# A change to a kernel

A Trainium2 kernel in raw Bass. Each change is traced through the code before it is run; then its result is given, and at the end why.

## The inputs

From the reference program:

~~~python
D_MODEL = 1024
BATCH = 1
SEQ = 256
DEPTH = 1
SSD_D_INNER = 1024
SSD_HEAD_DIM = 64
SSD_HEADS = SSD_D_INNER // SSD_HEAD_DIM
SSD_GROUPS = 2
SSD_STATE = 128
SSD_CONV = 4
SSD_CHUNK = 128
SSD_CONV_DIM = SSD_D_INNER + 2 * SSD_GROUPS * SSD_STATE
ATTN_HEAD_DIM = 128
ATTN_HEADS_PER_GROUP = 4
DILATED_GROUPS = ((128, 1), (512, 4), (2048, 16))
ATTN_HEADS = ATTN_HEADS_PER_GROUP * len(DILATED_GROUPS)
ATTN_WIDTH = ATTN_HEADS * ATTN_HEAD_DIM
ATTN_OUT_WIDTH = ATTN_HEADS_PER_GROUP * ATTN_HEAD_DIM
POOL_WINDOWS = (2, 4, 8, 16)
POOL_WIDTH = 1024
POOL_GROUP_WIDTH = POOL_WIDTH // len(POOL_WINDOWS)
N_BRANCHES = 3
D_FF = 4 * D_MODEL
EPS = 1e-6
IN_SIZES = (SSD_D_INNER, SSD_CONV_DIM, SSD_HEADS, ATTN_WIDTH, ATTN_WIDTH, ATTN_WIDTH, POOL_WIDTH, N_BRANCHES * D_MODEL)
IN_WIDTH = SSD_D_INNER + SSD_CONV_DIM + SSD_HEADS + 3 * ATTN_WIDTH + POOL_WIDTH + N_BRANCHES * D_MODEL
DEPTH_2 = 2
HEAD_DIM = 64
A_Q_HEADS = 8
A_KV_HEADS = 2
WINDOW = 128
N_BUCKETS = 32
def setup_inputs(seed=0):
    out = dict(first_inputs(seed))
    for name, value in second_inputs(seed + 1).items():
        if name != "x":
            out[name + "_2"] = value
    return out
def setup_inputs(seed=0):
    import zlib
    import numpy as np
    out = dict(_drawn_inputs(seed))
    spreads = {}
    factors = {'conv_b': 8.0,
     'd_skip': 6.009,
     'ssd_norm_w': 3.493,
     'q_norm_w': 7.292,
     'k_norm_w': 6.938,
     'pool_scale': 3.257,
     'rel_bias_2': 3.86,
     'norm_mix_w_2': 5.2,
     'norm_ffn_w_2': 6.277,
     'final_norm_w_2': 25.036,
     'attn_sinks_2': 48.611,
     'dn_norm_w_2': 8.0,
     'lru_conv_b_2': 39.894,
     'lru_gate_a_b_2': 200.0,
     'lru_gate_x_b_2': 64.0,
     'moe_router_b_2': 28.536}
    for name, (base, spread) in spreads.items():
        noise = np.random.default_rng([zlib.crc32(name.encode()), seed]).standard_normal(out[name].shape)
        drawn = base * np.exp(spread * noise) if base else spread * noise
        out[name] = jnp.asarray(drawn.astype(out[name].dtype))
    for name, factor in factors.items():
        out[name] = (out[name] * factor).astype(out[name].dtype)
    return out
~~~

## The kernel

This version passes the check below. Parts that the changes do not touch are left out, as marked.

~~~python
import math
from contextlib import ExitStack
import numpy as np
import concourse.bass as bass
from concourse import mybir
P = 128
F32 = mybir.dt.float32
F32R = mybir.dt.float32r
ACT = mybir.ActivationFunctionType
ALU = mybir.AluOpType
AX = mybir.AxisListType
D = 1024
S = 256
KT = D // P
TT = S // P
NEG = -1.0e30
# ... lines 17 to 23 left out
EXPERTS = 8
ROUNDS = TT * EXPERTS
# ... lines 26 to 35 left out
def constant_columns():
# ... lines 37 to 39 left out
    parts = {
# ... lines 41 to 47 left out
        "causal_neg": np.where(k <= m, 0.0, NEG),
        "causal64_neg": np.where((k <= m) & block, 0.0, NEG),
        "eps": np.full((P, 1), EPS),
# ... lines 51 to 56 stand in the diff
        if w == 1:
            parts["level1"] = -1.0 * (same & (m % 2 == 1) & (k % 2 == 0))
        else:
            parts[f"level{w}"] = same & (k % (2 * w) >= w) & (m % (2 * w) < w)
    for g, w in enumerate(POOL_WINDOWS):
# ... lines 62 to 106 left out
LATER_STAGES = ("ff1", "ff2", "ffn", "ffn_down", "cd_xy", "cd_y", "cd_sc", "cd_out")
# ... lines 108 to 110 left out
class Plan:
# ... lines 112 to 117 left out
    def add(self, name, chunks):
        self.stage[name] = (len(self.chunks), self.steps)
        for pieces, kt, n, steps in chunks:
            self.steps += steps
            per = PART // n
            first = len(self.parts)
            if name in SPLIT_STAGES:
                self.parts += [(len(self.chunks), k, min(k + per, kt)) for k in range(0, kt, per)]
            self.parts_of.append(range(first, len(self.parts)))
            self.chunks.append((pieces, kt, n, self.steps))
# ... lines 128 to 142 left out
    def down(name, a, rows, steps=1):
# ... lines 144 to 177 left out
    both = []
# ... lines 179 to 202 left out
    def __call__(self, ins, sem=None):
        sem = sem or self.step
# ... lines 205 to 207 left out
    def settle(self):
        self.eng.wait_ge(*self.last)
# ... lines 210 to 214 left out
SRAW, SX, SZ, SXC, SXX, SXD, SB, SST, SCB = 4096, 7296, 10368, 12416, 14464, 16512, 17536, 17792, 18816
SE, SMASK = 6144, 19416
FH, FT, FP = 2048, 13312, 15360
XN, EG, EH, ES, ESEL, ELAST, EROW, EY, MO, FROW = 10240, 12288, 13312, 14336, 15360, 15616, 15872, 16128, 17152, 18176
EROWS = (9216, 11264)
GATE1, GATE2, GATE_LAST, LAST_AT, LAST_TMP = 400, 402, 404, 406, 408
# ... lines 221 to 230 left out
LOUT, LRAW, LX, LY, LB, LR, LI, LA = 0, 3072, 5248, 7296, 9344, 12416, 14464, 16512
LOW_SC = 4224
LH = LOUT
# ... lines 234 to 242 left out
UNITS = 6
HALVES = 2 * RING + 1
SLAB = 3072
SLAB_PART = SLAB // 2
SUMS_AT = {2: 5, 4: 1}
def build(nc, w, consts_dram, const_at, out, scratch):
    with ExitStack() as ctx:
        def sb(name, *shape):
            return ctx.enter_context(nc.sbuf_tensor(name, [P, *shape], F32))
        sems = {}
        def sem(name):
            if name not in sems:
                sems[name] = ctx.enter_context(nc.semaphore(name))
            return sems[name]
# ... lines 257 to 260 left out
        gain = sb("gain", D)
        shift = sb("shift", 2, 2 * KT)
# ... lines 263 to 265 left out
        router = sb("router", KT, EXPERTS)
        small = sb("small", 640)
        rounds = ctx.enter_context(nc.sbuf_tensor("rounds", [P, 3 + 2 * TT], mybir.dt.int32))
        slot_of = sb("slot_of", TT, ROUNDS + 1)
        h_low = ctx.enter_context(nc.sbuf_tensor("h_low", [P, KT, S], F32R))
        with ExitStack() as early:
            part_high = early.enter_context(nc.sbuf_tensor("part_high", [P, HIGHS, PART], F32R))
            slab, ada, arena_t, ring, hT = (
                early.enter_context(nc.sbuf_tensor(name, [P, *shape], F32))
# ... lines 275 to 277 left out
        with ExitStack() as rounded:
            _, arena_split, ring_low, h_high = (
                rounded.enter_context(nc.sbuf_tensor(name, [P, *shape], F32R))
# ... lines 281 to 286 left out
        def split_sb(name, *shape):
            return ctx.enter_context(nc.sbuf_tensor(name, [P, *shape], F32R))
        HALF = SLOT // 2
        w_high, w_low = split_sb("w_high", 3, HALF), split_sb("w_low", 2, HALF)
        tokens_hl = split_sb("tokens_hl", 2, KT, P)
# ... lines 292 to 294 left out
        ps = ctx.enter_context(nc.psum_tensor("ps", [P, 8, 512], F32))
        A = alloc_views(arena_t)
        slab_a = A(SLAB_AT, 3, 2 * D)
        slab_b = slab[:].rearrange("p a n -> p (a n)").rearrange("p (a n) -> p a n", n=D)
        TABLES = {"pool": ("pool_first0", "dist00", POOL_AT), "dist": ("dist00", "bucket_line", DIST_AT)}
        def con(name):
            o, n = const_at[name]
            return consts[:, o:o + n]
        def table(name):
            first, _, at = TABLES[name[:4]]
# ... lines 305 to 317 left out
        ident, ones = con("ident"), con("ones")
        plan = make_plan(w)
        slopes = alibi_slopes(HEADS)
        SPREAD = {"dt_bias": (0, 16), "a_log": (16, 16), "d_skip": (32, 16), "attn_sinks_2": (48, 8),
                  "dn_a_log_2": (56, 8), "dn_dt_bias_2": (64, 8), "moe_router_b_2": (72, 8)}
        def spr(name):
            o, n = SPREAD[name]
            return spread[:, o:o + n]
        ssd_ident16, ssd_causal16 = (arena_t[:, SMASK + 64 * i:SMASK + 64 * i + 64].bitcast(mybir.dt.bfloat16)
                                     for i in range(2))
# ... lines 328 to 338 stand in the diff
        def cd_tile(x_, k):
            return cd_tiles(x_, k, k + 1)
# ... lines 341 to 346 left out
        lin_done = sem("lin_done")
# ... lines 348 to 352 left out
        def lin0(name):
            return plan.stage[name][1]
# ... lines 355 to 375 left out
        def _(sp):
# ... lines 377 to 389 left out
            for i, (pieces, kt, n, _) in enumerate(plan.chunks):
# ... lines 391 to 403 left out
                for name, stage in (("dist", "v"), ("pool", "pool_mix")):
                    if i == plan.stage[stage][0]:
                        first, end, at = TABLES[name]
# ... lines 407 to 412 left out
                if i == plan.stage["qkv_b"][0]:
                    skew = bass.AP(tensor=scratch.tensor, offset=127, ap=[[8 * 384 - 1, P], [384, 8], [1, 256]])
                    sp.wait_ge(lin_done, lin0("ff2") + 8)
                    sp.dma_start(A(T5_OFF, 8, 256), skew).then_inc(sem("bias_in"), 16)
                for off, src in pieces:
                    m = src.shape[1] * src.shape[2]
                    dst = ring[:, i % RING, off:off + m].rearrange("p (k n) -> p k n", n=src.shape[2])
                    sp.dma_start(dst, src).then_inc(w_landed[i % RING], 16)
# ... lines 421 to 430 left out
            def expert_weights(before, e, from_half=0):
                for m in range(from_half, E_STEPS):
                    sp.wait_ge(sem("low_ready"), e * E_STEPS + (before * E_STEPS + m - HALVES + 1))
                    expert_half(e, m)
            for m in range(2 * RING):
                if m % 2 == 0:
                    sp.wait_ge(lin_done, plan.chunks[len(plan.chunks) - RING + m // 2][3])
                expert_half(0, m)
            sp.wait_ge(sem("routed"), 1)
            expert_half(0, 2 * RING)
# ... lines 441 to 447 stand in the diff
                    expert_weights(EXPERTS, e)
            sp.end_ifs()
            for t in range(TT):
                for h in range(2):
                    sl = slice(h * 512, (h + 1) * 512)
                    sp.wait_ge(sem("x_final"), 2 * TT + 2 * t + h + 1)
                    sp.dma_start(out[0, t * P:(t + 1) * P, sl], A(EROWS[t], D)[:, sl]).then_inc(out_written, 16)
            sp.wait_ge(out_written, 16 * 2 * TT)
# ... lines 456 to 465 left out
        def _(pool):
            first = ada_w[0].rearrange("(p k) n -> p k n", p=P)
# ... lines 468 to 483 left out
            for u in range(1, UNITS):
                pool.wait_ge(sem("mod_summed"), 2 * u + 1)
# ... lines 486 to 491 left out
                for j in range(2 * KT):
# ... lines 493 to 495 left out
                    rows = ada_w[u // 2].rearrange("(p k) n -> p k n", p=P)[:, j // 2, c:c + SLAB_PART]
                    pool.dma_start(slab[:, j % 2, :], rows).then_inc(sem(f"slab_full{j % 2}"), 16)
                if u == 3:
# ... lines 499 to 503 left out
                    pool.wait_ge(sem("operand_ready"), OPERAND_READY["beta_decay"])
# ... lines 505 to 507 left out
                    for t in range(TT):
                        pool.wait_ge(sem("kv_copied"), 2 + t + 1)
                        nc.gpsimd.tensor_tensor(by_head(kdec[:, t, :]), by_head(kbg[:, t, :]), per_token(SEG + 16, t), ALU.mult
                                                ).then_inc(sem("kv_scaled"), 1)
# ... lines 512 to 524 stand in the diff
            G = nc.gpsimd
            def two(c):
                return small[:, c:c + 2]
            top = two(568), two(570)
            gate = two(GATE1), two(GATE2)
# ... lines 530 to 543 left out
            L.settle()
            L(G.tensor_tensor(two(LAST_AT), back[0], back[1], ALU.add))
            L.settle()
# ... lines 547 to 553 stand in the diff
            for j in range(2):
                L(G.tensor_tensor(gate[j], gate[j], in_last[j], ALU.subtract))
            L(G.tensor_tensor(two(GATE_LAST), in_last[0], in_last[1], ALU.add))
            pool.wait_ge(sem("pool_moved"), 16)
            pool.dma_start(A(EROW, TT * P), last_slots.rearrange("(a n) -> a n", a=1).broadcast_to([P, TT * P])
# ... lines 559 to 586 left out
        def _(pe):
# ... lines 588 to 592 left out
            def h_ready(u, t, k):
                pe.wait_ge(sem("h_odd" if k % 2 else "h_even"), (u - 1) * KT + 4 * t + k // 2 + 1)
# ... lines 595 to 699 left out
                                pe.wait_ge(sem("mod_taken"), unit + 2)
# ... lines 701 to 713 left out
                            mm.then_inc(sem("down_out"), 1)
# ... lines 715 to 726 left out
                mm.then_inc(sem("mod_summed"), 1)
# ... lines 728 to 732 left out
                mm.then_inc(sem("mod_summed"), 1)
# ... lines 734 to 738 left out
                mm.then_inc(sem("mod_summed"), 1)
# ... lines 740 to 743 left out
                mm.then_inc(sem("mod_summed"), 1)
            def turn_token(u, t):
                src = A(XN_OF[u], TT, D)
                pe.wait_ge(sem("x_scaled"), TT * u + t + 1)
                for k in range(KT):
                    mm = pe.transpose(ps[:, 4 * t + k % 2, (k // 2) * P:(k // 2 + 1) * P], src[:, t, k * P:(k + 1) * P],
                                      ident)
                mm.then_inc(sem("h_turned"), 1)
            def stay_awake(bank, n):
                for _ in range(n):
                    pe.matmul(ps[:, bank, :], ident, consts[:, 0:512], start=True, stop=True)
            def turn_first(t):
                pe.wait_ge(sem("x_scaled"), t + 1)
                for k in range(KT):
                    mm = pe.transpose(first_turned(t, k), A(XN_OF[0], TT, D)[:, t, k * P:(k + 1) * P], ident)
                mm.then_inc(sem("h_turned"), 1)
# ... lines 760 to 763 left out
                    pe.wait_ge(sem("mod_taken"), u + 2)
# ... lines 765 to 772 left out
            pe.wait_ge(sem("operand_ready"), OPERAND_READY["line_lhs"])
# ... lines 774 to 914 left out
            pe.wait_ge(sem("operand_ready"), OPERAND_READY["dtA"])
            pe.matmul(ps[:, 5, 0:32], con("until"), small[:, 32:64], start=True, stop=True)
            pe.matmul(ps[:, 5, 32:48], con("after"), dtA[:, 0, :], start=True, stop=True).then_inc(sem("product_done"), 1)
# ... lines 918 to 942 left out
                pe.wait_ge(sem("operand_ready"), OPERAND_READY[f"y_normed{t}"])
# ... lines 944 to 946 left out
                mm.then_inc(sem("product_done"), 1)
# ... lines 948 to 956 left out
            mm.then_inc(sem("product_done"), 1)
# ... lines 958 to 965 left out
            mm.then_inc(sem("product_done"), 1)
            token_part("z", 0, 3, z0)
            pe.wait_ge(sem("operand_ready"), OPERAND_READY["xs_taken"])
            token_part("z", 1, 0, z1)
            pe.wait_ge(sem("operand_ready"), OPERAND_READY["ssd_inputs"])
# ... lines 971 to 974 left out
            mm.then_inc(sem("product_done"), 1)
# ... lines 976 to 982 left out
            mm.then_inc(sem("product_done"), 1)
# ... lines 984 to 993 left out
                        pe.wait_ge(sem("operand_ready"), OPERAND_READY["yoff_out"])
# ... lines 995 to 1006 left out
                pe.wait_ge(sem("operand_ready"), OPERAND_READY[f"mix_done{t}"])
# ... lines 1008 to 1010 left out
                mm.then_inc(sem("product_done"), 1)
# ... lines 1012 to 1025 left out
                    pe.wait_ge(sem("gain_out"), 1)
# ... lines 1027 to 1045 left out
            pe.wait_ge(sem("gain_out"), 2)
# ... lines 1047 to 1114 left out
            pe.wait_ge(sem("operand_ready"), OPERAND_READY["dn_g"])
# ... lines 1116 to 1138 left out
                mm.then_inc(sem("product_done"), 1)
# ... lines 1140 to 1179 left out
            pe.wait_ge(sem("operand_ready"), OPERAND_READY["kb"])
# ... lines 1181 to 1309 left out
                        mm.then_inc(sem("down_out"), 1)
# ... lines 1311 to 1317 left out
                        pe.wait_ge(sem("gain_out"), 3)
# ... lines 1319 to 1323 left out
            def lru_product(at, g0):
                wt = A(at, KT, P)
                pe.wait_ge(sem("tables_in"), 64)
                for g in range(g0, g0 + 4):
                    if g >= 4:
                        pe.wait_ge(sem("lru_gate"), 2 * (g - 3))
                    else:
                        pe.wait_ge(sem("vector2"), 1 + g // 2)
# ... lines 1332 to 1335 left out
                    mm.then_inc(sem("product_done"), 1)
            for c in range(7):
# ... lines 1338 to 1343 left out
                if c == 1:
                    pe.wait_ge(sem("gain_out"), 4)
                name, first = (("cd_xy", 0), ("cd_y", 3), ("cd_sc", 4))[(c >= 3) + (c >= 4)]
                feature_chunk(name, c - first, 2 * (c % 2) if c else 6, first_of=None if c else 4)
# ... lines 1348 to 1366 stand in the diff
            pe.matmul(ps[:, 1, 8:16], con("until"), mask[:, 1, :], start=False, stop=True).then_inc(sem("routed"), 1)
            pe.matmul(ps[:, 7, 0:8], ones, mask[:, 0, :], start=True, stop=False)
            pe.matmul(ps[:, 7, 0:8], ones, mask[:, 1, :], start=False, stop=True).then_inc(sem("routed"), 1)
            xn, hidden = A(XN, TT, D), A(EH, 2, 512)
# ... lines 1371 to 1383 left out
            def number_tokens():
                for t in range(TT):
                    mm = pe.matmul(ps[:, 4, 0:1], select[:, t, :], con("token_number")[:, t:t + 1], start=(t == 0),
                                   stop=(t == TT - 1))
                mm.then_inc(sem("routed"), 1)
            def turn_fetched():
                for k in range(KT):
                    mm = pe.transpose(ps[:, k // 4, (k % 4) * P:(k % 4 + 1) * P], xn[:, 0, k * P:(k + 1) * P], ident)
# ... lines 1392 to 1398 stand in the diff
                def last_product(m, acts, k0):
                    high, low = (a.rearrange("p (k n) -> p k n", n=D) for a in half_of(m)[1:])
                    pe.wait_ge(sem("high_ready"), i * E_STEPS + (m + 1))
                    for h in range(2):
                        sl = slice(h * 512, (h + 1) * 512)
# ... lines 1404 to 1436 left out
                                pe.wait_ge(sem("tokens_low"), i * 2 + (half + 1))
# ... lines 1438 to 1456 left out
            pe.wait_ge(sem("tokens_low"), n_rounds * 2 + 2)
# ... lines 1458 to 1461 left out
                              start=True, stop=True).then_inc(sem("product_done"), 1)
        @block.scalar
        def _(act):
            L = Lane(act, sem("act_step"))
            eps = con("eps")
            def f(o, i, fn, s=None, **kw):
                L(nc.scalar.activation(o, i, fn, **kw), s)
            def copy(o, i, s=None):
                L(nc.scalar.copy(o, i), s)
# ... lines 1471 to 1476 left out
            def root_table():
                f(small[:, 630:631], eps, ACT.Sqrt)
            def half_squares(u, t, h):
                sl = slice(h * 512, (h + 1) * 512)
                ss, root = small[:, 626 + t:627 + t], small[:, 632 + t:633 + t]
                f(A(XN_OF[u], TT, D)[:, t, sl], x[:, t, sl], ACT.Square, accum_out=ss)
                L.settle()
                if h == 0:
                    f(root, ss, ACT.Identity, bias=eps, scale=1.0 / D)
                else:
                    f(root, ss, ACT.Sqrt, sem("norm_root"), bias=root, scale=1.0 / D)
                L.settle()
            def turned_odd(u, t, tiles=range(1, KT, 2)):
                dst = A(H_OF[u], KT, S) if u in H_OF else hT
                act.wait_ge(sem("h_turned"), TT * u + t + 1)
                for k in tiles:
                    f(dst[:, k, t * P:(t + 1) * P], ps[:, 4 * t + k % 2, (k // 2) * P:(k // 2 + 1) * P], ACT.Identity,
                      sem("h_odd"), scale=shift[:, u % 2, k:k + 1],
# ... lines 1495 to 1498 left out
            def norm_stage(u):
                root_table()
                act.wait_ge(sem("mod_taken"), u + 2)
                for t in range(TT):
                    for h in range(2):
                        if u not in H_OF and (t, h) == (1, 1):
                            turned_odd(u, 0)
                        act.wait_ge(sem("x_added"), 4 * (u - 1) + 2 * t + h + 1)
                        half_squares(u, t, h)
                if u in H_OF:
                    order = ((0, 1), (0, 3), (1, 1), 0, (1, 3), 1, (0, 5), (1, 5), 2, (0, 7), (1, 7), 3)
                    turned = 0
                    for step in order:
                        if step in range(4):
                            act.wait_ge(sem("h_odd"), (u - 1) * KT + turned)
                            act.wait_ge(sem("h_even"), (u - 1) * KT + 4 + step + 1)
                            h_high(u, step)
                        else:
                            turned_odd(u, step[0], step[1:])
                            turned += 1
                else:
                    turned_odd(u, 1)
                act.wait_ge(sem("mod_summed"), 2 * u + 3)
                copy(gain[:], ps[:, 2:4, :].rearrange("p a n -> p (a n)"), sem("gain_out"))
# ... lines 1523 to 1546 left out
                act.wait_ge(sem("mod_taken"), (r + 1) // 2)
# ... lines 1548 to 1570 left out
            act.wait_ge(sem("h_turned"), 2)
# ... lines 1572 to 1685 left out
            act.wait_ge(sem("product_done"), PRODUCT_DONE["acum_mm"])
# ... lines 1687 to 1710 left out
            act.wait_ge(sem("product_done"), PRODUCT_DONE["cb_mm"])
# ... lines 1712 to 1717 left out
            act.wait_ge(sem("product_done"), PRODUCT_DONE["state_mm"])
# ... lines 1719 to 1767 left out
                act.wait_ge(sem("product_done"), PRODUCT_DONE[f"y_turned{t}"])
# ... lines 1769 to 1780 left out
                act.wait_ge(sem("product_done"), PRODUCT_DONE[f"mix_turned{t}"])
# ... lines 1782 to 1834 left out
            def raw_copy(g):
                act.wait_ge(lin_done, lin0("qkv_b") + g + 1)
                copy(pair(raw, g)[:, :, 3:259], ps[:, g % 2, :].rearrange("p (a b) -> p a b", a=2), sem("ab_out1"))
# ... lines 1838 to 1887 left out
            act.wait_ge(sem("product_done"), PRODUCT_DONE["dn_gc"])
# ... lines 1889 to 1913 left out
            act.wait_ge(sem("product_done"), PRODUCT_DONE["dn_gcb"])
# ... lines 1915 to 1947 left out
                    act.wait_ge(sem("operand_ready"), OPERAND_READY[f"dn_oss{t}"])
# ... lines 1949 to 1981 left out
            def lru_sigmoid(name, ns):
                for n in ns:
                    act.wait_ge(sem("product_done"), PRODUCT_DONE[f"{name}{n // 2}"])
                    f(A(LR if name == "lru_a" else LI, KT, S)[:, n, :],
                      ps[:, 4 + n // 2, (n % 2) * S:(n % 2 + 1) * S], ACT.Sigmoid, sem("lru_gate"),
                      bias=col("lru_gate_a_b_2" if name == "lru_a" else "lru_gate_x_b_2", n))
# ... lines 1988 to 1990 left out
            for c in range(7):
# ... lines 1992 to 1994 left out
                if c == 4:
                    L.settle()
                    for n in range(KT):
                        f(A(LA, KT, S)[:, n, :], A(LR, KT, S)[:, n, :], ACT.Exp, sem("scalar2") if n == KT - 1 else None,
                          scale=small[:, 408 + n:409 + n])
# ... lines 2000 to 2009 left out
                    act.wait_ge(sem("vector2"), 3)
# ... lines 2011 to 2018 left out
                for j in range(2):
                    g = 2 * c + j
                    act.wait_ge(lin_done, plan.chunks[cd_chunks[c]][3] - 1 + j)
                    two = ps[:, g % 4 if c else 6 + g, :].rearrange("p (a b) -> p a b", a=2)
                    if g < 4:
# ... lines 2024 to 2027 left out
                        for n in (2 * g, 2 * g + 1):
                            f(A(LX, KT, S)[:, n, :], raw[:, n, 0:S], ACT.Identity, sem("cd_out1") if n % 2 else None,
                              scale=col("lru_conv_w_2", n), bias=col("lru_conv_b_2", n))
                    elif g < 8:
                        f(A(LY, KT, S)[:, 2 * g - 8:2 * g - 6, :], two, ACT.Gelu_apprx_tanh, sem("cd_out1"))
                    else:
                        copy(A(LB, 12, S)[:, 2 * g - 16:2 * g - 14, :], two, sem("cd_out1"))
# ... lines 2035 to 2038 left out
            cd_high(4, A(LH + 1536, 512), 6)
            feed(cd_out + 1)
# ... lines 2041 to 2052 stand in the diff
            def modulated(n, k):
                act.wait_ge(sem("gathered"), n)
                nc.scalar.activation(A(EG, KT, P)[:, k, :], ps[:, 0, k * P:(k + 1) * P], ACT.Identity,
                                     scale=shift[:, 1, k:k + 1], bias=shift[:, 1, KT + k:KT + k + 1])
# ... lines 2057 to 2067 stand in the diff
                    p = half_at(m)
                    landed = (16 * uses[p // 2] if half_landed[p] is w_landed[min(p // 2, RING - 1)] else 0)
                    act.wait_ge(half_landed[p], i * (16 * ROUND_USES) + (landed + 16 * (m // HALVES + 1)))
# ... lines 2071 to 2100 left out
                        f(root, ss, ACT.Sqrt, sem("norm_root"), bias=root, scale=1.0 / D)
                    L.settle()
        @block.vector
        def _(dve):
            L = Lane(dve, sem("dve_step"))
            V = nc.vector
            def tt(o, a, b, op, s=None):
                L(V.tensor_tensor(o, a, b, op), s)
            def ts(o, a, c1, op, c2=None, op2=None, s=None):
                if op2 is None:
                    L(V.tensor_scalar(o, a, c1, None, op), s)
                else:
                    L(V.tensor_scalar(o, a, c1, c2, op, op2), s)
            def stt(o, a, c, b, op, op2, s=None):
                L(V.scalar_tensor_tensor(out=o, in0=a, scalar=c, in1=b, op0=op, op1=op2), s)
            def copy(o, i, s=None):
                L(V.tensor_copy(o, i), s)
            def first_take(h):
                dve.wait_ge(sem("cols_out"), len(row_n))
                dve.wait_ge(sem("mod_summed"), h + 1)
                four, more = slice(4 * h, 4 * h + 4), KT + 4 * h
# ... lines 2122 to 2139 left out
                dve.wait_ge(sem("h_turned"), TT)
# ... lines 2141 to 2160 left out
                   A(REL_AT, 8)[0:33, :].unsqueeze(2).broadcast_to([33, 8, P]), ALU.mult, sem("operand_ready"))
# ... lines 2162 to 2205 left out
                dve.wait_ge(sem("mod_summed"), 2 * u + 2)
# ... lines 2207 to 2211 left out
                copy(shift[:, u % 2, KT:2 * KT], sums[:, 0:KT], sem("mod_taken"))
            def norm_rstd(u, t):
                dve.wait_ge(sem("norm_root"), TT * u + t + 1)
# ... lines 2215 to 2217 left out
                ts(A(XN_OF[u], TT, D)[:, t, :], x[:, t, :], small[:, 602 + t:603 + t], ALU.mult, s=sem("x_scaled"))
            def turned_even(u, t, tiles=range(0, KT, 2)):
                dst = A(H_OF[u], KT, S) if u in H_OF else hT
                dve.wait_ge(sem("h_turned"), TT * u + t + 1)
# ... lines 2222 to 2225 left out
                       s=sem("h_even"))
# ... lines 2227 to 2243 left out
            def residual(u, tmp, last, chunk=None, parts=()):
                def add(t, h):
                    sl = slice(h * 512, (h + 1) * 512)
                    if t + h < 2:
                        dve.wait_ge(sem("down_out"), 9 + 3 * (u - 1) + 2 * t + h + 1)
                    else:
                        dve.wait_ge(lin_done, last)
                    tt(tmp[:, t, sl], gain[:, sl], ps[:, 4 + 2 * t + h, :], ALU.mult)
                    L.settle()
                    tt(x[:, t, sl], x[:, t, sl], tmp[:, t, sl], ALU.add, sem("x_added"))
                def norm(t):
                    norm_rstd(u, t)
                    norm_apply(u, t)
                add(0, 0)
                add(0, 1)
                add(1, 0)
                if u in H_OF:
                    add(1, 1)
                    norm(0)
                    norm(1)
                    turned_even(u, 0)
                    turned_even(u, 1)
                    for r in range(4):
                        h_lows(u, (r,))
                        if r in parts:
                            feed(chunk, r, r + 1)
                else:
                    norm(0)
                    add(1, 1)
                    turned_even(u, 0)
                    norm(1)
                    turned_even(u, 1)
# ... lines 2276 to 2282 left out
                            dve.wait_ge(sem("down_out"), 3 * i + 2 * t + h + 1)
# ... lines 2284 to 2832 left out
            def scan_pair(i):
# ... lines 2834 to 2837 left out
                two = A(LH + 512 * i, 512)
                tt(two, two, A(LY + 512 * i, 512), ALU.mult, sem("cd_product"))
            for c in range(7):
# ... lines 2841 to 2870 left out
                else:
                    if c in (1, 2):
# ... lines 2873 to 2876 left out
                        L(V.memset(small[:, 638:639], 0.0), sem("vector2"))
# ... lines 2878 to 2893 left out
            feed(cd_out + 1, 3)
            for j in range(14, 16):
                slab_add(5, j)
            slabs_end()
            for i in range(2):
# ... lines 2899 to 2937 stand in the diff
                for t in range(TT):
                    ins = V.tensor_scalar(select[:, t, :], con("slot_number"), slot_of[:, t, bass.ds(i, 1)], None,
                                          ALU.is_equal)
                return ins
            build_selection(0).then_inc(sem("selected"), 1)
            dve.wait_ge(sem("routed"), 3)
            L(V.tensor_reduce(best[:, 0:1], ps[:, 7, 0:8], AX.X, ALU.max))
            L.settle()
            ts(best[:, 1:2], best[:, 0:1], P + 0.5, ALU.is_gt, 1.0 * EXPERTS, ALU.mult)
# ... lines 2947 to 2968 stand in the diff
                for k in tiles:
                    ins = V.tensor_scalar(gathered[:, k, :], ps[:, k // 4, (k % 4) * P:(k % 4 + 1) * P],
                                          shift[:, 1, k:k + 1], shift[:, 1, KT + k:KT + k + 1], ALU.mult, ALU.add)
                return ins
            def gathered_low(n, four):
                dve.wait_ge(sem("tokens_high"), n)
                V.tensor_tensor(tokens_hl[:, 1, four], A(EG, KT, P)[:, four], tokens_hl[:, 0, four].bitcast(F32),
                                ALU.subtract).then_inc(sem("tokens_low"), 1)
# ... lines 2977 to 2999 stand in the diff
                    dve.wait_ge(lin_done, i * E_STEPS + (plan.steps + 4 * f + 4))
                    if f >= 2:
# ... lines 3002 to 3004 left out
                for m in range(E_STEPS):
# ... lines 3006 to 3010 left out
                    V.tensor_tensor(low, whole, high.bitcast(F32), ALU.subtract).then_inc(sem("low_ready"), 1)
# ... lines 3012 to 3018 left out
                    if m == 12:
                        dve.wait_ge(sem("routed"), i + 4)
                        V.tensor_copy(rounds[:, 2 + 2 * TT:3 + 2 * TT], ps[:, 4, 0:1]).then_inc(sem("slot_tokens"), 1)
# ... lines 3022 to 3040 left out
            for t in range(TT):
                for h in range(2):
                    sl = slice(h * 512, (h + 1) * 512)
# ... lines 3044 to 3046 left out
            for t in range(TT):
# ... lines 3048 to 3050 left out
                for h in range(2):
                    sl = slice(h * 512, (h + 1) * 512)
# ... lines 3053 to 3079 left out
~~~

## The check

Each version is built for the chip and then run in the instruction-level simulator with its race detector on. The run must end, and the outputs must be finite and agree with the reference within bounds. A version can fail by a data race, a semaphore race, a deadlock, NaN or inf, wrong values, a read of memory that it has not written, or a refusal by the build. The simulator fills memory that was never written with NaN and refuses most reads of bytes that still belong to an earlier tile.

## Change 1, to the kernel above

~~~diff
--- before.py
+++ after.py
@@ -51,6 +51,9 @@
         "eight_down": np.tile(8.0 - np.arange(8), (P, 1)),
         "slot_number": np.tile(np.arange(P) * 1.0, (P, 1)),
         "token_number": np.arange(P)[:, None] + P * np.arange(TT)[None, :],
+        "earlier": np.tile((np.arange(8)[:, None] < np.arange(8)[None, :]).reshape(1, 64), (P, 1)),
+        "first_rank": np.tile(np.arange(8) - 7.0, (P, 1)),
+        "second_rank": np.tile(np.arange(8) - 5.0, (P, 1)),
     }
     for w in LEVELS:
         same = (k // (2 * w)) == (m // (2 * w))
@@ -328,11 +331,14 @@
         ident16, causal16 = (arena_t[:, DMASK + 64 * i:DMASK + 64 * i + 64].bitcast(mybir.dt.bfloat16) for i in range(2))
         OPERAND_READY = {name: i + 1 for i, name in enumerate((
             "line_lhs", "dtA", "xs_taken", "ssd_inputs", "yoff_out", "y_normed0", "y_normed1", "mix_done0", "mix_done1",
-            "dn_g", "beta_decay", "kb", "dn_oss0", "dn_oss1"))}
+            "dn_g", "beta_decay", "kb", "dn_oss0", "dn_oss1", "router_bias"))}
         PRODUCT_DONE = {name: i + 1 for i, name in enumerate((
             "acum_mm", "xs_turned", "cb_mm", "state_mm", "yoff_mm", "y_turned0", "y_turned1",
             "mix_turned0", "mix_turned1", "dn_gc", "dn_beta", "dn_gcb", *(f"lru_{x_}{g}" for x_ in "ax" for g in range(4)),
-            *(f"last_{t}{h}" for t in range(TT) for h in range(2))))}
+            "router_shift", *(f"last_{t}{h}" for t in range(TT) for h in range(2))))}
+        VECTOR2 = {name: i + 1 for i, name in enumerate((
+            "conv0", "conv1", "lru_neg", "token_root0", "token_root1", "chosen", "margin", "rounds", "rows"))}
+        ROUTER_W, ROUTER_T, ROUTER_B, GREATER, RANK = MO + 64, MO + 128, MO + 200, MO + 256, MO + 400
         def cd_tiles(x_, k0, k1):
             off = ((LR if k0 < KT else LOUT) + k0 * S) if x_ == 0 else (LX + k0 * S if k0 < KT else LOW_SC + (k0 - KT) * S)
             return AR(off, (k1 - k0) * S)
@@ -441,7 +447,7 @@
             expert_weights(0, 0, HALVES)
             with sp.Fori(1, EXPERTS) as e:
                 expert_weights(0, e)
-            sp.wait_ge(sem("vector2"), 6)
+            sp.wait_ge(sem("vector2"), VECTOR2["rounds"])
             more = sp.value_load(rounds[0:1, 1:2], min_val=0, max_val=EXPERTS)
             with sp.If(more > 0):
                 with sp.Fori(0, EXPERTS) as e:
@@ -512,13 +518,14 @@
                         pool.wait_ge(sem("kv_scaled"), 2 * t + 1)
                         nc.gpsimd.tensor_tensor(by_head(kbg[:, t, :]), by_head(kbg[:, t, :]), per_token(SBG, t), ALU.mult
                                                 ).then_inc(sem("kv_scaled"), 1)
-            four = slice(0, 4)
-            pool.wait_ge(sem("gathered_ready"), 1)
-            nc.gpsimd.tensor_copy(tokens_hl[:, 0, four], A(EG, KT, P)[:, four]).then_inc(sem("tokens_high"), 1)
-            pool.wait_ge(sem("tokens_high"), 1)
-            nc.gpsimd.tensor_tensor(tokens_hl[:, 1, four], A(EG, KT, P)[:, four], tokens_hl[:, 0, four].bitcast(F32),
-                                    ALU.subtract).then_inc(sem("tokens_low"), 1)
-            pool.wait_ge(sem("vector2"), 6)
+            for n in range(2):
+                four = slice(4 * n, 4 * n + 4)
+                pool.wait_ge(sem("gathered_ready"), n + 1)
+                nc.gpsimd.tensor_copy(tokens_hl[:, 0, four], A(EG, KT, P)[:, four]).then_inc(sem("tokens_high"), 1)
+                pool.wait_ge(sem("tokens_high"), n + 1)
+                nc.gpsimd.tensor_tensor(tokens_hl[:, 1, four], A(EG, KT, P)[:, four], tokens_hl[:, 0, four].bitcast(F32),
+                                        ALU.subtract).then_inc(sem("tokens_low"), 1)
+            pool.wait_ge(sem("vector2"), VECTOR2["rows"])
             n_rounds = pool.value_load(rounds[0:1, 0:1], min_val=EXPERTS, max_val=ROUNDS)
             slot_token = rounds[:, 2 + 2 * TT:3 + 2 * TT].bitcast(mybir.dt.uint32)
             L = Lane(pool, sem("pool_step"))
@@ -547,7 +554,7 @@
             L(G.tensor_scalar(two(LAST_AT), two(LAST_AT), -1.0, None, ALU.add))
             L.settle()
             pool.dma_start(last_slots.rearrange("(p t) -> p t", t=TT), two(LAST_AT)).then_inc(sem("pool_moved"), 16)
-            pool.wait_ge(sem("vector2"), 7)
+            pool.wait_ge(sem("scalar2"), 5)
             for j in range(2):
                 L(G.tensor_tensor(in_last[j], in_last[j], gate[j], ALU.mult))
             L.settle()
@@ -1348,19 +1355,27 @@
             pe.wait_ge(sem("lru_gate"), 16)
             down_parts("cd_out", 3, cd_tile, lambda k: pe.wait_ge(sem("pair_split"), PAIRS0["cd"] + k // 2 + 1), 5)
             pe.wait_ge(sem("mod_taken"), 7)
+            def turn_raw(t, h):
+                pe.wait_ge(sem("x_added"), 16 + 2 * t + h + 1)
+                for k in range(4 * h, 4 * h + 4):
+                    mm = pe.transpose(ps[:, 4 * t + k % 2, (k // 2) * P:(k // 2 + 1) * P], x[:, t, k * P:(k + 1) * P], ident)
+                mm.then_inc(sem("h_turned"), 1)
+            def router_logits(t):
+                for k in range(KT):
+                    pe.wait_ge(sem("h_even" if t else "h_odd"), 4 * KT + 1 + k // 4)
+                    mm = pe.matmul(ps[:, 6, t * 8:(t + 1) * 8], hT[:, k, t * P:(t + 1) * P], A(ROUTER_W, KT, EXPERTS)[:, k, :],
+                                   start=(k == 0), stop=(k == KT - 1))
+                return mm
+            turn_raw(0, 0)
+            turn_raw(0, 1)
+            turn_raw(1, 0)
+            pe.wait_ge(sem("operand_ready"), OPERAND_READY["router_bias"])
+            pe.matmul(ps[:, 6, 16:24], ones, A(ROUTER_B, EXPERTS), start=True, stop=True).then_inc(sem("product_done"), 1)
+            turn_raw(1, 1)
+            router_logits(0)
+            router_logits(1).then_inc(sem("routed"), 1)
             modulation_gain()
-            turn_token(5, 0)
-            for t in range(TT):
-                for k in range(KT):
-                    if (t, k) == (0, 4):
-                        stay_awake(7, 2)
-                        turn_token(5, 1)
-                    h_ready(5, t, k)
-                    mm = pe.matmul(ps[:, 6, t * 8:(t + 1) * 8], hT[:, k, t * P:(t + 1) * P], router[:, k, :],
-                                   start=(k == 0), stop=(k == KT - 1))
-            mm.then_inc(sem("routed"), 1)
-            stay_awake(7, 2)
-            pe.wait_ge(sem("vector2"), 4)
+            pe.wait_ge(sem("vector2"), VECTOR2["chosen"])
             mask = A(MO, TT, EXPERTS)
             pe.matmul(ps[:, 1, 0:8], con("until"), mask[:, 0, :], start=True, stop=True)
             pe.matmul(ps[:, 1, 8:16], ones, mask[:, 0, :], start=True, stop=False)
@@ -1392,7 +1407,7 @@
                 mm.then_inc(sem("gathered"), 1)
             pe.wait_ge(sem("selected"), 1)
             gather(sem("gathered"))
-            pe.wait_ge(sem("vector2"), 6)
+            pe.wait_ge(sem("vector2"), VECTOR2["rounds"])
             pe.wait_ge(sem("gain_out"), 5)
             n_rounds = pe.value_load(rounds[0:1, 0:1], min_val=EXPERTS, max_val=ROUNDS)
             with pe.Fori(0, n_rounds) as i:
@@ -2041,12 +2056,29 @@
             for i in range(2):
                 cd_high(5, A(LB + 2048 + 512 * i, 512), 8 + 2 * i)
             feed(cd_out + 2)
-            norm_stage(5)
+            root_table()
+            def raw_copy(h):
+                act.wait_ge(sem("h_turned"), TT * 5 + h + 1)
+                copy(hT[:, 4 * h:4 * h + 4, 0:P].rearrange("p (c two) n -> p two c n", two=2),
+                     ps[:, 0:2, 2 * h * P:2 * (h + 1) * P].rearrange("p two (c n) -> p two c n", n=P), sem("h_odd"))
+            act.wait_ge(sem("mod_taken"), 7)
+            for t, h in ((0, 0), (0, 1), (1, 0), (1, 1)):
+                if (t, h) == (1, 1):
+                    raw_copy(0)
+                    raw_copy(1)
+                act.wait_ge(sem("x_added"), 16 + 2 * t + h + 1)
+                half_squares(5, t, h)
+            for t in range(TT):
+                act.wait_ge(sem("vector2"), VECTOR2[f"token_root{t}"])
+                f(A(XN, TT, D)[:, t, :], x[:, t, :], ACT.Copy, sem("x_scaled"), scale=small[:, 602 + t:603 + t])
+            f(small[:, 630:631], eps, ACT.Sigmoid)
             act.wait_ge(sem("x_scaled"), TT * 6)
             act.dma_start(token_rows.rearrange("(t p) n -> p t n", p=P), A(XN, TT, D)).then_inc(sem("rows_moved"), 16)
-            act.wait_ge(sem("vector2"), 5)
-            for t in range(TT):
-                f(small[:, 500 + t:501 + t], small[:, 502 + t:503 + t], ACT.Exp, sem("scalar2"))
+            act.wait_ge(sem("mod_summed"), 13)
+            copy(gain[:], ps[:, 2:4, :].rearrange("p a n -> p (a n)"), sem("gain_out"))
+            act.wait_ge(sem("vector2"), VECTOR2["margin"])
+            f(small[:, GATE1:GATE1 + 2], small[:, 502:504], ACT.Sigmoid, sem("scalar2"), scale=-1.0)
+            f(small[:, GATE2:GATE2 + 2], small[:, 502:504], ACT.Sigmoid, sem("scalar2"))
             def gathered_high(n):
                 act.wait_ge(sem("gathered_ready"), n)
                 nc.scalar.copy(tokens_hl[:, 0], A(EG, KT, P)).then_inc(sem("tokens_high"), 1)
@@ -2057,11 +2089,15 @@
             def store_output(block, copied):
                 act.wait_ge(sem("expert_out"), copied)
                 act.dma_start(expert_rows[bass.ds(block * P, P), :], A(EY, D)).then_inc(sem("rows_moved"), 16)
-            act.wait_ge(sem("vector2"), 6)
+            act.wait_ge(sem("vector2"), VECTOR2["rounds"])
             n_rounds = act.value_load(rounds[0:1, 0:1], min_val=EXPERTS, max_val=ROUNDS)
             act.wait_ge(sem("rows_moved"), 32)
             act.dma_start(A(FROW, D), w["final_norm_w_2"].rearrange("(a n) -> a n", a=1).broadcast_to([P, D])
                           ).then_inc(sem("rows_moved"), 16)
+            act.wait_ge(sem("gathered"), 2)
+            for k in range(4, KT):
+                f(A(EG, KT, P)[:, k, :], ps[:, 1, (k - 4) * P:(k - 3) * P], ACT.Identity,
+                  sem("gathered_ready") if k == KT - 1 else None, scale=shift[:, 1, k:k + 1], bias=shift[:, 1, KT + k:KT + k + 1])
             with act.Fori(0, n_rounds) as i:
                 for m in range(E_STEPS):
                     whole, high, _ = half_of(m)
@@ -2899,39 +2935,83 @@
                 cd_low(i + 5, flat(yd[:, 2 * i:2 * i + 2, :]), 8 + 2 * i)
             feed(cd_out + 2)
             modulation_take(5, col("norm_ffn_w_2", 8, 8))
-            residual(5, A(LI, TT, D), lin0("cd_out") + 6)
-            dve.wait_ge(sem("routed"), 1)
+            by_expert = lambda c: shift[:, 1, c:c + KT].unsqueeze(2).broadcast_to([P, KT, EXPERTS])
+            L.settle()
+            tt(A(ROUTER_W, KT, EXPERTS), router[:], by_expert(0), ALU.mult)
+            tt(A(ROUTER_T, KT, EXPERTS), router[:], by_expert(KT), ALU.mult)
+            L.settle()
+            bias = A(ROUTER_B, EXPERTS)
+            L(V.tensor_reduce(bias, A(ROUTER_T, KT, EXPERTS).rearrange("p k e -> p e k"), AX.X, ALU.add))
+            L.settle()
+            tt(bias[0:1], bias[0:1], spr("moe_router_b_2")[0:1], ALU.add, sem("operand_ready"))
+            tmp = A(LI, TT, D)
+            def add(t, h):
+                sl = slice(h * 512, (h + 1) * 512)
+                if t + h < 2:
+                    dve.wait_ge(sem("down_out"), 9 + 3 * 4 + 2 * t + h + 1)
+                else:
+                    dve.wait_ge(lin_done, lin0("cd_out") + 6)
+                tt(tmp[:, t, sl], gain[:, sl], ps[:, 4 + 2 * t + h, :], ALU.mult)
+                L.settle()
+                tt(x[:, t, sl], x[:, t, sl], tmp[:, t, sl], ALU.add, sem("x_added"))
+            def token_root(t):
+                dve.wait_ge(sem("norm_root"), TT * 5 + t + 1)
+                L(V.reciprocal(small[:, 602 + t:603 + t], small[:, 632 + t:633 + t]), sem("vector2"))
+            add(0, 0)
+            add(0, 1)
+            add(1, 0)
+            token_root(0)
+            add(1, 1)
+            for h in range(2):
+                dve.wait_ge(sem("h_turned"), TT * 5 + 2 + h + 1)
+                copy(hT[:, 4 * h:4 * h + 4, P:2 * P].rearrange("p (c two) n -> p two c n", two=2),
+                     ps[:, 4:6, 2 * h * P:2 * (h + 1) * P].rearrange("p two (c n) -> p two c n", n=P), sem("h_even"))
+            token_root(1)
+            dve.wait_ge(sem("product_done"), PRODUCT_DONE["router_shift"])
+            copy(bias, ps[:, 6, 16:24])
+            L.settle()
             lg = small[:, 504:520].rearrange("p (t e) -> p t e", t=2)
-            eq = small[:, 520:536].rearrange("p (t e) -> p t e", t=2)
-            rank = con("eight_down").unsqueeze(1).broadcast_to([P, 2, 8])
+            spare = small[:, 520:536].rearrange("p (t e) -> p t e", t=2)
             pick = [small[:, 536 + 16 * i:552 + 16 * i].rearrange("p (t e) -> p t e", t=2) for i in range(2)]
             top, best = [small[:, 568 + 2 * i:570 + 2 * i] for i in range(2)], small[:, 572:574]
-            tt(lg, ps[:, 6, 0:16].rearrange("p (t e) -> p t e", t=2),
-               spr("moe_router_b_2").unsqueeze(1).broadcast_to([P, 2, 8]), ALU.add)
-            L.settle()
-            for i in range(2):
-                L(V.tensor_reduce(top[i], lg, AX.X, ALU.max))
-                L.settle()
-                for t in range(TT):
-                    stt(eq[:, t, :], lg[:, t, :], top[i][:, t:t + 1], con("eight_down"), ALU.is_equal, ALU.mult)
-                L.settle()
-                L(V.tensor_reduce(best, eq, AX.X, ALU.max))
-                L.settle()
-                tt(pick[i], eq, best.unsqueeze(2).broadcast_to([P, 2, 8]), ALU.is_equal)
-                L.settle()
-                if i == 0:
-                    stt(lg, pick[0], 2.0 * NEG, lg, ALU.mult, ALU.add)
-                    L.settle()
+            both = lambda name: con(name).unsqueeze(1).broadcast_to([P, TT, EXPERTS])
+            dve.wait_ge(sem("routed"), 1)
+            for t in range(TT):
+                stt(lg[:, t, :], ps[:, 6, 8 * t:8 * t + 8], small[:, 602 + t:603 + t], bias, ALU.mult, ALU.add)
+            L.settle()
+            greater = A(GREATER, TT, EXPERTS, EXPERTS)
+            pairs = [P, TT, EXPERTS, EXPERTS]
+            tt(greater, lg.unsqueeze(3).broadcast_to(pairs), lg.unsqueeze(2).broadcast_to(pairs), ALU.is_ge)
+            L.settle()
+            tt(greater, greater, con("earlier").rearrange("p (a b) -> p a b", b=EXPERTS).unsqueeze(1).broadcast_to(pairs),
+               ALU.mult)
+            L.settle()
+            ahead, behind = (A(RANK + 16 * i, TT, EXPERTS) for i in range(2))
+            L(V.tensor_reduce(ahead, greater.rearrange("p t a b -> p t b a"), AX.X, ALU.add))
+            L(V.tensor_reduce(behind, greater, AX.X, ALU.add))
+            L.settle()
+            tt(ahead, ahead, behind, ALU.subtract)
+            L.settle()
             mask = A(MO, TT, EXPERTS)
-            tt(mask, pick[0], pick[1], ALU.add, sem("vector2"))
+            tt(mask, ahead, both("second_rank"), ALU.is_lt, sem("vector2"))
+            tt(pick[0], ahead, both("first_rank"), ALU.is_equal)
+            L(V.memset(slot_of[:, :, ROUNDS:], -1.0))
+            L(V.tensor_reduce(top[0], lg, AX.X, ALU.max))
+            L.settle()
+            tt(pick[1], mask, pick[0], ALU.subtract)
+            ts(spare, mask, -1.0, ALU.add, NEG, ALU.mult)
+            L.settle()
+            tt(lg, lg, spare, ALU.add)
+            L.settle()
+            L(V.tensor_reduce(top[1], lg, AX.X, ALU.min))
+            L.settle()
             tt(small[:, 502:504], top[1], top[0], ALU.subtract, sem("vector2"))
-            L(V.memset(slot_of[:, :, ROUNDS:], -1.0))
             dve.wait_ge(sem("routed"), 2)
             ranks = ps[:, 1, 0:16].rearrange("p (t e) -> p t e", t=2)
-            tt(lg, ranks, mask, ALU.mult)
+            tt(spare, ranks, mask, ALU.mult)
             L.settle()
             for r in range(TT):
-                ts(slot_of[:, :, r * EXPERTS:(r + 1) * EXPERTS], lg, -1.0 - P * r, ALU.add)
+                ts(slot_of[:, :, r * EXPERTS:(r + 1) * EXPERTS], spare, -1.0 - P * r, ALU.add)
             L.settle()
             select = A(ESEL, TT, P)
             def build_selection(i):
@@ -2947,22 +3027,17 @@
             L.settle()
             ts(best[:, 0:1], best[:, 1:2], 1.0 * EXPERTS, ALU.add)
             L.settle()
-            copy(rounds[:, 0:2], best)
-            over = A(MO + 64, TT, EXPERTS)
-            ts(over, lg, P + 0.5, ALU.is_gt, 1.0 * (EXPERTS - 1) * P, ALU.mult)
-            L.settle()
-            tt(over, over, lg, ALU.add)
-            L.settle()
-            stt(over, rank, -1.0 * P, over, ALU.mult, ALU.add)
+            copy(rounds[:, 0:2], best, sem("vector2"))
+            over = A(RANK + 32, TT, EXPERTS)
+            ts(over, spare, P + 0.5, ALU.is_gt, 1.0 * (EXPERTS - 1) * P, ALU.mult)
+            L.settle()
+            tt(over, over, spare, ALU.add)
+            L.settle()
+            stt(over, both("eight_down"), -1.0 * P, over, ALU.mult, ALU.add)
             L.settle()
             for j in range(2):
                 tt(pick[j], pick[j], over, ALU.mult)
-                L.settle()
-                L(V.tensor_reduce(top[j], pick[j], AX.X, ALU.add))
-                L.settle()
-                ts(top[j], top[j], (EXPERTS + 1.0) * P - 1.0, ALU.add)
-            L.settle()
-            L(V.memset(small[:, 638:639], 0.0), sem("vector2"))
+            L.settle()
             gathered = A(EG, KT, P)
             def modulate(n, tiles):
                 dve.wait_ge(sem("gathered"), n)
@@ -2977,23 +3052,15 @@
             def copy_half(h):
                 sl = slice(h * 512, (h + 1) * 512)
                 V.tensor_tensor(A(EY, D)[:, sl], ps[:, 4 + h, :], gain[:, sl], ALU.mult).then_inc(sem("expert_out"), 1)
+            modulate(1, range(0, 4)).then_inc(sem("gathered_ready"), 1)
+            for j in range(2):
+                L(V.tensor_reduce(top[j], pick[j], AX.X, ALU.add))
+            L.settle()
+            for j in range(2):
+                ts(top[j], top[j], (EXPERTS + 1.0) * P - 1.0, ALU.add)
+            L.settle()
+            L(V.memset(small[:, 638:639], 0.0), sem("vector2"))
             n_rounds = dve.value_load(rounds[0:1, 0:1], min_val=EXPERTS, max_val=ROUNDS)
-            for h in range(2):
-                modulate(h + 1, range(4 * h, 4 * h + 4)).then_inc(sem("gathered_ready"), 1)
-            first, second = small[:, GATE1:GATE1 + 2], small[:, GATE2:GATE2 + 2]
-            e = small[:, 500:502]
-            dve.wait_ge(sem("scalar2"), 5)
-            ts(first, e, 1.0, ALU.add)
-            L.settle()
-            L(V.reciprocal(first, first))
-            L.settle()
-            tt(second, e, first, ALU.mult, sem("vector2"))
-            dve.wait_ge(sem("gathered_ready"), 2)
-            dve.wait_ge(sem("tokens_low"), 1)
-            V.tensor_copy(tokens_hl[:, 0, 4:8], gathered[:, 4:8]).then_inc(sem("tokens_high"), 1)
-            dve.wait_ge(sem("tokens_high"), 2)
-            V.tensor_tensor(tokens_hl[:, 1, 4:8], gathered[:, 4:8], tokens_hl[:, 0, 4:8].bitcast(F32), ALU.subtract
-                            ).then_inc(sem("tokens_low"), 1)
             with dve.Fori(0, n_rounds) as i:
                 def hidden_product(f):
                     dve.wait_ge(sem("moe_silu"), i * GU + (f + 1))
~~~

### Trace

1. Hunks in order.
- Constants: `earlier`, `first_rank`, `second_rank` (80 columns).
- Name tables: `router_bias`, `router_shift`, `VECTOR2`; arena offsets `ROUTER_W` to `RANK`.
- SP, PE and ACT waits renamed to `VECTOR2["rounds"]`.
- Pool: both halves of `tokens_hl`; waits on `gathered_ready`, then `rows`, then `scalar2` 5.
- PE: `turn_raw` into banks 0, 1, 4, 5; bias product and logits in bank 6.
- ACT: `raw_copy`, scaling into XN, sigmoid gates, gain copy, and EG tiles 4 to 7 with an increment of `gathered_ready`.
- DVE: folded router weights, adds, copies of banks 4 and 5, new ranking, `modulate(1, ...)` only.

2. `vector2` count. The first three names are the old increments. Then token_root 0 and 1 give 4 and 5, mask 6, margin 7, the `rounds` copy 8, and the last memset 9. PE waits 6, ACT 7 then 8, SP 8, Pool 9. All match the table. `scalar2`: the old two Exps reached 5, and the two Sigmoids now reach 5.

3. Other counters. `h_turned` stands at 10 before unit 5. Four `turn_raw` calls give 11 to 14. ACT waits 11 and 12; DVE waits `TT*5+2+h+1` = 13 and 14. `h_odd` and `h_even` start at 32, and PE waits 33 for k 0..3 and 34 for k 4..7. `x_added` waits are 17 to 20. `norm_root` is 11 and 12, `mod_summed` 13 equals the former 2*5+3, and `operand_ready` 15 and the `product_done` order are met by one increment each. `x_scaled` goes from 10 to 12 on ACT, after DVE work that ACT has waited for. No cycle shows: PE needs `chosen` only after `modulation_gain`.

4. Router arithmetic. W' = router times scale, and raw x times W', scaled by `small[602+t]`, is the normalised product. The bias is the per-partition sum of router times shift, with the router bias added on partition 0 only; `ones` then sums over partitions. DVE settles before `tensor_reduce`, before the partition-0 add, and before the bias copy is read. Values agree.

5. Ranking. `earlier[a,b]` is a<b. `ahead[b]` counts earlier entries that are at least as large, and `behind[a]` counts later ones that a beats. The rank is ahead + (7-e) - behind, so ahead-behind = rank - 7 + e. The first choice equals e-7, and the top two are below e-5. Ties give the earlier expert. The patterns are [P,2,8,8], three free dimensions. `spare = (mask-1)*NEG` is +1e30 off the mask, so the minimum is the second logit. Margin is second minus first; sigmoid(-margin) and sigmoid(margin) are the former 1/(1+e) and e/(1+e).

6. Arena. ROUTER_W is 17216..17280, T 17280..17344, B 17352..17360, GREATER 17408..17536, RANK with `over` 17552..17600. All lie below FROW 18176. LA (16512..18560) overlaps them; the scan lines that last use it are left out, so that stays open. No other printed tensor of this stage sits there. The constants grow by 320 bytes, and the total cannot be formed.

7. Are bank accesses kept apart? After `add(1, 1)` raises `x_added` to 20, PE starts `turn_raw(1, 1)` in banks 4 and 5, columns 256..511. DVE meanwhile needs only `h_turned` 13 to read columns 0..255 of those banks. Nothing orders the two. Likewise ACT's `raw_copy(0)` needs only 11 while `turn_raw(0, 1)` may still write banks 0 and 1, and `copy(bias, ps[:, 6, 16:24])` is unordered with the logits products in bank 6. The bytes are disjoint in all three. The Trainium skill's PSUM page says a TensorE write and another engine's access to one bank and quadrant in the same cycle is a collision, and says to guard by bank. This is a real chip hazard, though it shows only when the accesses overlap in time.

8. `gathered_ready`. Pool does `pool.wait_ge(sem("gathered_ready"), n + 1)`. At n=0 it waits for 1 and reads EG tiles 0..3. Those come from DVE: `modulate(1, range(0, 4)).then_inc(sem("gathered_ready"), 1)`. The other increment is now ACT's, on k == 7, after `act.wait_ge(sem("gathered"), 2)`. Formerly DVE made both, in queue order.

9. Does anything put ACT's increment after DVE's? ACT's preceding waits are `rounds` (8), `rows_moved` 32 and `gathered` 2. DVE raises 8 before five more `over`/`pick` operations and before `modulate`. `gathered` is raised by PE within `gather`, which the printed part starts after `selected` 1, with no wait for `modulate(1)` shown. The second 16 of `rows_moved` has no visible source, yet a link to `modulate` would need a producer that follows it. Pool's own waits offer no closure: `rows` (9), which does follow `modulate`, is awaited only after both trips.

10. Trip by hand: PE puts `gathered` at 2, and DVE is in the `over` chain. ACT runs four Identity activations, and the last makes `gathered_ready` 1. Pool passes its first wait and reads EG 0..3, which DVE has not written. In the other order DVE supplies the 1. The same threshold is thus met by either increment. The removed DVE waits on `gathered_ready` 2 and `tokens_low` 1 belonged to DVE's own split and ordered nothing here.

11. Remaining places. `tokens_high` and `tokens_low` are now both raised by Pool alone before the loop, in order. EG 4..7 is written by ACT from bank 1 while DVE reads bank 0, so those banks differ. ACT's gain copy follows token_root1, hence after the last add has read gain.

12. Weighing. Two weaknesses stand. The bank overlaps come earlier but touch disjoint columns and depend on timing. The unordered pair of increments on `gathered_ready` is there on every schedule and can release Pool onto unwritten tiles. The likeliest forecast is a reported semaphore race, with a PSUM bank conflict as the nearest alternative.

Verdict before the run: it fails with a semaphore race (chance of passing: 14 in 100).

### Result

The version failed with a data race.

~~~text
PsumBankConflict: PSUM bank conflict (core 0): Activation READ(ps) and the earlier PE WRITE(ps) both use PSUM bank 0, partitions 0-31, and nothing orders them: the earlier instruction is PE instruction #6448 and engine Activation is only synchronized with PE instructions through #6445.
Prior Instruction I-8822 :  PE Matmult out=[dt.float32@ps_set+384:[[4096, 128], [1, 128]]] in=[dt.float32@consts_set:[[2139, 128], [1, 128]], dt.float32@x_set+768:[[2048, 128], [1, 128]]] start_tensor_calc=True stop_tensor_calc=True is_transpose=True tile_size=(128, 128) tile_position=(0, 0) 
Current Instruction I-11347 : ACT TensorCopy wait:S[h_turned]>=11 out=[dt.float32@hT_set:[[2048, 128], [256, 2], [512, 2], [1, 128]]] in=[dt.float32@ps_set:[[4096, 128], [512, 2], [1, 256]]]  update:S[h_odd]++1
~~~

## Trying a fix

Step 7 found it: `raw_copy(0)` waits for `h_turned` 11, ordering it through PE #6445, while #6448 of `turn_raw(0, 1)` writes bank 0. The copies need completed turns. Step 7's DVE copies and bias read share the slip; steps 8 to 10's `gathered_ready` pair needs an order.

~~~diff
--- before.py
+++ after.py
@@ -2059,5 +2059,5 @@
             root_table()
             def raw_copy(h):
-                act.wait_ge(sem("h_turned"), TT * 5 + h + 1)
+                act.wait_ge(sem("h_turned"), TT * 5 + 2)
                 copy(hT[:, 4 * h:4 * h + 4, 0:P].rearrange("p (c two) n -> p two c n", two=2),
                      ps[:, 0:2, 2 * h * P:2 * (h + 1) * P].rearrange("p two (c n) -> p two c n", n=P), sem("h_odd"))
@@ -2096,4 +2096,5 @@
                           ).then_inc(sem("rows_moved"), 16)
             act.wait_ge(sem("gathered"), 2)
+            act.wait_ge(sem("gathered_ready"), 1)
             for k in range(4, KT):
                 f(A(EG, KT, P)[:, k, :], ps[:, 1, (k - 4) * P:(k - 3) * P], ACT.Identity,
@@ -2964,11 +2965,8 @@
             add(1, 1)
             for h in range(2):
-                dve.wait_ge(sem("h_turned"), TT * 5 + 2 + h + 1)
+                dve.wait_ge(sem("h_turned"), TT * 5 + 4)
                 copy(hT[:, 4 * h:4 * h + 4, P:2 * P].rearrange("p (c two) n -> p two c n", two=2),
                      ps[:, 4:6, 2 * h * P:2 * (h + 1) * P].rearrange("p two (c n) -> p two c n", n=P), sem("h_even"))
             token_root(1)
-            dve.wait_ge(sem("product_done"), PRODUCT_DONE["router_shift"])
-            copy(bias, ps[:, 6, 16:24])
-            L.settle()
             lg = small[:, 504:520].rearrange("p (t e) -> p t e", t=2)
             spare = small[:, 520:536].rearrange("p (t e) -> p t e", t=2)
@@ -2977,4 +2975,6 @@
             both = lambda name: con(name).unsqueeze(1).broadcast_to([P, TT, EXPERTS])
             dve.wait_ge(sem("routed"), 1)
+            copy(bias, ps[:, 6, 16:24])
+            L.settle()
             for t in range(TT):
                 stt(lg[:, t, :], ps[:, 6, 8 * t:8 * t + 8], small[:, 602 + t:603 + t], bias, ALU.mult, ALU.add)
~~~

Waits for 12 and 14 put each copy behind both turns of its bank pair, and `routed` 1 puts the bias read behind the logits. ACT's increment of `gathered_ready` now follows DVE's. No count changes, and the printed waits form no cycle. The unseen source of `rows_moved` 32 could close one if it lies behind Pool's token split, and the reuse of LA's columns or a refused access pattern could still show. A pass is likelier than not. Chance of passing: 73 in 100.

The patched version failed with a data race.

~~~text
RaceCondition: Single-core race (core 0)
READ(arena) without proper synchronization with prior op WRITE(arena) which is Activation instruction #830, but this READ is only synchronized with Activation instructions through #829.
Prior Instruction I-11356 : ACT Activation wait:S[vector2]>=4 out=[dt.float32@arena_set+10240:[[19968, 128], [1, 1024]]] in=[dt.float32@x_set:[[2048, 128], [1, 1024]], 0, dt.float32@small_set+602:[[640, 128], [1, 1]], 0] func=ActivationFunctionType.Copy  update:S[x_scaled]++1
Current Instruction I-8877 :  PE Matmult wait:S[selected]>=1 out=[dt.float32@ps_set:[[4096, 128], [1, 128]]] in=[dt.float32@arena_set+15360:[[19968, 128], [1, 128]], dt.float32@arena_set+10240:[[19968, 128], [1, 128]]] start_tensor_calc=True stop_tensor_calc=False tile_size=(128, 128) tile_position=(0, 0) 
~~~

### A second try, on top of the first

The run shows the bank conflict gone and another fault, which it hid, now showing. PE I-8877 is the first product of `gather`: it waits for `selected` 1 and reads the arena at 15360, `ESEL`, and 10240, `XN`. The prior I-11356 is Activation #830, the scaling of token tile 0 into `XN`, which waits for `vector2` 4 and raises `x_scaled`. PE is synchronized with Activation only through #829. Before change 1, `turn_token` made PE wait for `x_scaled`; the change removed both calls, and its `f(A(XN, TT, D)[:, t, :], ...)` line moved the scaling to Activation. `selected` follows DVE's work alone. A repair needs both scaled tiles finished before `gather`, which reads `XN` for both: `x_scaled` goes from 10 to 12. The wait belongs at the gather, as the products before it do not read `XN`.

~~~diff
--- before.py
+++ after.py
@@ -1407,4 +1407,5 @@
                 mm.then_inc(sem("gathered"), 1)
             pe.wait_ge(sem("selected"), 1)
+            pe.wait_ge(sem("x_scaled"), TT * 6)
             gather(sem("gathered"))
             pe.wait_ge(sem("vector2"), VECTOR2["rounds"])
~~~

The wait for 12 covers both Activation increments, so PE is ordered behind #830 and the tile 1 scaling. Neither needs anything from the gather: each needs only `vector2` 4 or 5, so no cycle forms, and no count changes. The gain copy reaches DVE's later use through PE's `gain_out` 5 wait. Still open are the left-out loop and tail, where a removed DVE wait such as `scalar2` 5 may have ordered something, and `rows_moved` 32. Chance of passing: 74 in 100.

The patched version passed the check.

The check confirms the five edits of the two tries together, and no chip ran them. They cure both reported faults; no run tested the `gathered_ready` wait, the DVE copies' wait or the moved bias read alone. Given up is copying a token's first half during its second half's turns, and reading the bias before the logits. "`selected` follows DVE's work alone" is false: DVE first waits for PE's `routed` 2. The scalings do not need "only `vector2` 4 or 5" either: Activation also waits before them for `h_turned` 12 and `x_added` 20, and neither of these needs the gather. That `gather` reads both `XN` tiles was guessed from left-out lines.

## Why change 1 failed

The rule that decides the first fault goes by bank and partition quadrant, not by bytes: two engines' accesses there must be ordered even at disjoint columns. It stands in the message and on the Trainium skill's PSUM page.

In the passing kernel the same parity layout was safe, because `turned_odd` waited for an `h_turned` that was raised after all eight transposes of a token.

The second fault follows a plainer rule: a reader on another engine must be ordered after the write, as by a wait, directly or through a chain of waits, for a count that the completion of the writer, or of a later compute instruction on the writer's engine, raises. Before the change, `turn_token` made PE wait for `x_scaled`, and that also covered the later `gather`.

The result on a chip can be wrong: the PSUM page measured status 1004 and wrong reads for overlaps of two engines in one bank and quadrant at disjoint columns. Whether these accesses would overlap in time was not run.

The trace in hindsight. Step 7 found the reported pair and two siblings, then discounted them: "it shows only when the accesses overlap in time". Step 12 ranked them below `gathered_ready` because they "depend on timing". It was assumed that the check needs an actual overlap. The race detector looks for missing order, and that pair comes earlier in the program than `gathered_ready`, so it should have ranked first.

The fault of steps 8 to 10 stands in the code as printed, where no line orders the two increments. The patched version does not have it: ACT waits for `gathered_ready` 1 before its four activations and its increment. How the checker would have reported it alone was not run.

Step 3 left one place untested. It noted that ACT now raises `x_scaled`, but did not ask who still waits for it. The run of the first try shows that PE's `gather` did not.

To carry over. When one wait for a whole PSUM bank is split into waits for halves, check that each count covers every write to that bank and quadrant that does not itself wait for the read, since disjoint columns do not help. An unordered bank pair that is met earlier outranks a later semaphore fault, even if its overlap depends on timing. When a write moves to another engine or a wait is removed, look for every later reader that the old wait covered.
